# A change to a kernel

A Trainium2 kernel in raw Bass. Each change is traced through the code before it is run; then its result is given, and at the end why.

## The inputs

From the reference program:

~~~python
D_MODEL = 1024
BATCH = 1
SEQ = 512
DEPTH = 2
BLOCK_Q = 128
EPS = 1e-6
SB_HEADS = 8
SB_HEAD_DIM = 64
MLA_HEADS = 8
MLA_Q_LORA = 256
MLA_KV_LORA = 128
MLA_NOPE = 64
MLA_ROPE = 32
MLA_V = 64
ROPE_THETA = 10000.0
DSA_HEADS = 8
DSA_HEAD_DIM = 64
IDX_HEADS = 8
IDX_DIM = 32
TOPK_MAX = 256
REL_BUCKETS = 32
REL_MAX_DIST = 128
N_BRANCH = 3
BRANCH_WIDTH = 512
IN_SIZES = (SB_HEADS * SB_HEAD_DIM, SB_HEADS * SB_HEAD_DIM, SB_HEADS * SB_HEAD_DIM,
            MLA_Q_LORA, MLA_KV_LORA, MLA_ROPE,
            DSA_HEADS * DSA_HEAD_DIM, DSA_HEAD_DIM, DSA_HEAD_DIM,
            IDX_HEADS * IDX_DIM, IDX_DIM, IDX_HEADS,
            BRANCH_WIDTH, BRANCH_WIDTH, BRANCH_WIDTH,
            N_BRANCH * D_MODEL)
D_IN = sum(IN_SIZES)
kernel_name = 'hybrid_sb_mla_dsa_gated_block'
_gather_rows = jax.vmap(lambda a, i: a[i])
_drawn_inputs = setup_inputs
def setup_inputs(seed: int = 0) -> dict:
    key = jax.random.key(seed)
    ks = jax.random.split(key, 17)
    f32 = jnp.float32
    def nrm(k, shape, scale):
        return jax.random.normal(k, shape, f32) * scale
    def gain(k, shape):
        return 1.0 + 0.02 * jax.random.normal(k, shape, f32)
    x = jax.random.normal(ks[0], (BATCH, SEQ, D_MODEL), f32)
    offset = jax.random.randint(ks[1], (BATCH, 1), 0, 1024, dtype=jnp.int32)
    positions = offset + jnp.arange(SEQ, dtype=jnp.int32)[None, :]
    return {
        'x': x,
        'positions': positions,
        'norm_g': gain(ks[2], (DEPTH, D_MODEL)),
        'w_in': nrm(ks[3], (DEPTH, D_MODEL, D_IN), D_MODEL ** -0.5),
        'mla_q_norm_g': gain(ks[4], (DEPTH, MLA_Q_LORA)),
        'mla_kv_norm_g': gain(ks[5], (DEPTH, MLA_KV_LORA)),
        'mla_w_uq': nrm(ks[6], (DEPTH, MLA_Q_LORA, MLA_HEADS * (MLA_NOPE + MLA_ROPE)), MLA_Q_LORA ** -0.5),
        'mla_w_ukv': nrm(ks[7], (DEPTH, MLA_KV_LORA, MLA_HEADS * (MLA_NOPE + MLA_V)), MLA_KV_LORA ** -0.5),
        'mla_q_g': gain(ks[8], (DEPTH, MLA_NOPE + MLA_ROPE)),
        'mla_k_g': gain(ks[9], (DEPTH, MLA_NOPE + MLA_ROPE)),
        'dsa_q_g': gain(ks[10], (DEPTH, DSA_HEAD_DIM)),
        'dsa_k_g': gain(ks[11], (DEPTH, DSA_HEAD_DIM)),
        'rel_bias': nrm(ks[12], (REL_BUCKETS, DSA_HEADS), 0.5),
        'gate_b': nrm(ks[13], (DEPTH, N_BRANCH, D_MODEL), 0.02),
        'w_branch': nrm(ks[14], (DEPTH, N_BRANCH, BRANCH_WIDTH, D_MODEL), BRANCH_WIDTH ** -0.5),
        'w_out': nrm(ks[15], (DEPTH, D_MODEL, D_MODEL), D_MODEL ** -0.5),
    }
def setup_inputs(seed=0):
    import zlib
    import numpy as np
    out = dict(_drawn_inputs(seed))
    spreads = {}
    factors = {'norm_g': 3.956,
     'mla_q_norm_g': 8.0,
     'mla_kv_norm_g': 8.0,
     'mla_q_g': 8.0,
     'mla_k_g': 8.0,
     'dsa_q_g': 8.0,
     'dsa_k_g': 8.0,
     'gate_b': 8.0}
    for name, (base, spread) in spreads.items():
        noise = np.random.default_rng([zlib.crc32(name.encode()), seed]).standard_normal(out[name].shape)
        drawn = base * np.exp(spread * noise) if base else spread * noise
        out[name] = __import__('jax').numpy.asarray(drawn.astype(out[name].dtype))
    for name, factor in factors.items():
        out[name] = (out[name] * factor).astype(out[name].dtype)
    return out
~~~

## The kernel

This version passes the check below. Parts that the changes do not touch are left out, as marked.

~~~python
from contextlib import ExitStack
import math
import numpy as np
import concourse.bass as bass
from concourse import mybir
ALU = mybir.AluOpType
ACT = mybir.ActivationFunctionType
F32 = mybir.dt.float32
F32R = mybir.dt.float32r
BF16 = mybir.dt.bfloat16
I32 = mybir.dt.int32
AX_X = mybir.AxisListType.X
P = 128
D = 1024
S = 512
# ... lines 16 to 29 left out
SIZES = dict(sa_q=512, sa_k=512, sa_v=512, c_q=Q_LORA, c_kv=KV_LORA, k_pe=ROPE, ds_q=512, ds_k=HD,
# ... lines 31 to 75 left out
N_MATS = 8
def slab_plan():
    plan = ["small", "ix_q", "sa_q0", "sa_k0", "sa_v0", "sa_v1",
            "ckv_dsk", "sa_q1", "ds_q0", "sa_k1", "c_q", "ds_q1", "uq", "ukv"]
    for n in range(3):
        plan += [f"z{n}_0", f"z{n}_1"]
        for half in range(2):
            plan += [f"g{n}_{2 * half}", f"g{n}_{2 * half + 1}", f"up{n}_{half}"]
    plan += [f"out{c}_{j}" for c in range(2) for j in range(2)]
    return plan
SLABS = slab_plan()
NS = len(SLABS)
SLAB_NO = {n: i for i, n in enumerate(SLABS)}
RAW, RING = 2, 2
INDEX_UNITS = [(h, t) for h in range(HEADS) for t in range(1, ST)]
N_STICK = HEADS * ST
# ... lines 92 to 101 stand in the diff
FILL_SPLIT = {"ds_q0": 5, "sa_k1": 7, "c_q": 13, "ds_q1": 17, "uq": 21, "ukv": 27}
CQ_SPLIT = 24
SEQ = (2, 3, 0, 1)
FIRST_LOADS = 10
BIAS_OUT = 4
N_GAINS = 7
class Signal:
    def __init__(self, sem, name, known):
        self.sem, self.name, self.known = sem, name, known
        self.n, self.events = 0, {}
    def tick(self, *event, by=1):
        self.n += by
        self.events[event] = self.n
        return self.sem, by
    def at(self, *event):
        return self.sem, self.known[self.name][event] if self.name in self.known else 1
def build(nc, x, positions, norm_g, w_in, q_norm_g, kv_norm_g, w_uq, w_ukv, mla_q_g, mla_k_g,
# ... lines 119 to 121 left out
    with ctx:
# ... lines 123 to 130 left out
        def place(name, shape, dt, at=None):
            size = int(np.prod(shape[1:])) * (2 if dt == BF16 else 4)
            size = (size + 31) // 32 * 32
            if at is None:
                at = cursor[0]
                cursor[0] += size
                assert cursor[0] <= base + arena_bytes, (name, cursor[0] - base)
            return nc.alloc_sbuf_tensor_at(name, shape, dt, offset=at), at + size
        def sb(name, shape, dt=F32):
            return place(name, shape, dt)[0]
# ... lines 141 to 168 left out
        sa_q_at = cursor[0]
        sa_q = sb("sa_q", [P, 4, S])
        sa_k = sb("sa_k", [P, 4, S])
# ... lines 172 to 174 left out
        q_head = place("q_head", [P, 2, S], F32, sa_q_at)[0]
        q_rs = place("q_rs", [P, S], F32, sa_q_at + 2 * tile_bytes)[0]
        k_head = place("k_head", [P, 2, S], F32, sa_q_at + 4 * tile_bytes)[0]
        v_b = place("v_b", [P, ST, BW], F32, sa_v_at)[0]
        y_dsa = place("y_dsa", [P, 4, S], F32, sa_v_at)[0]
# ... lines 180 to 184 left out
        bias = place("bias", [P, 2, STRIPS], F32, lora_at)[0]
# ... lines 186 to 191 left out
        soft, at = place("soft", [P, 3, S], F32, tmp_at)
        sp, at = place("sp", [P, 2, STRIPS], F32, at)
        gain_row = place("gain_row", [P, D], F32, at)[0]
        stick_a, end = place("stick_a", [P, 2, S], F32, at)
        probs, at = place("probs", [P, PR, S], F32, tmp_at)
        probs_t, at = place("probs_t", [P, PTR, S], F32, at)
        ix_q_hi, at = place("ix_q_hi", [P, 2, S], F32R, tmp_at)
        ix_q_lo, at = place("ix_q_lo", [P, 2, S], F32R, at)
        ix_k, at = place("ix_k_parts", [P, S], F32R, at)
        ix_relu, at = place("ix_relu", [P, 3, S], F32, at)
        assert at <= end, at - end
        ix_q = place("ix_q_parts", [P, HEADS, S], F32R, y_at)[0]
        cursor[0] = end
        assert cursor[0] <= base + arena_bytes, cursor[0] - base
        br_hi, at = place("br_hi", [P, 4, S], F32R, u_at)
        br_lo, at = place("br_lo", [P, 4, S], F32R, at)
        merged, at = place("merged", [P, KT, S], F32, at)
        assert at <= sa_v_at, (at, sa_v_at)
        gate, at = place("gate", [P, 4, S], F32, sa_v_at + 4 * S * 4)
# ... lines 211 to 216 stand in the diff
        pos_i = place("pos_i", [P, S], I32, sa_q_at)[0]
        pos_f = place("pos_f", [P, S], F32, sa_q_at + 2048)[0]
        edge = place("edge", [P, P], F32, sa_q_at + 4096)[0]
        step = place("step", [P, 4, P // 4], F32, sa_q_at + 8192)[0]
        step_f = place("step_w", [P, 32], F32, sa_q_at + 10240)[0]
        prev_f = place("prev_w", [P, 32], F32, sa_q_at + 11264)[0]
        reach = place("reach", [P, 8, S], F32, y_at)[0]
        bias_out = place("bias_out", [P, BIAS_OUT, S], F32, sa_v_at + 6 * S * 4)[0]
        take_f = place("take_f", [P, 2 * P], F32, sa_q_at + 12288)[0]
        ang = place("ang", [P, S], F32, sa_q_at + 16384)[0]
        turns = place("turns", [P, S], F32, sa_q_at + 18432)[0]
        bank = [ctx.enter_context(nc.psum_tensor(f"bank{i}", [P, S], F32)) for i in range(8)]
        NORM, Y = 6, 7
        consts_in = signal("consts_in")
        pos_in = signal("pos_in")
        x_in = signal("x_in")
# ... lines 233 to 242 left out
        dve_split = signal("dve_split")
        hi_ready = signal("hi_ready")
# ... lines 245 to 250 left out
        dense = signal("dense")
        act_evac = signal("act_evac")
# ... lines 253 to 280 left out
        gate_sig = signal("gate_sig")
        branch = signal("branch")
# ... lines 283 to 291 left out
        cleared = ctx.enter_context(nc.semaphore("cleared"))
        numbers = sorted(s.sem.num for s in signals.values())
        assert numbers == list(range(numbers[0], numbers[-1] + 1))
        def clear_signals(e):
            e.sem_clear(arrived)
            e.sem_clear(range(numbers[0], numbers[-1] + 1))
        def meet(e, n):
            e.drain().then_inc(arrived, 1)
            e.wait_ge(cleared, n)
        dense_tiles = (["ix_k", "k_pe"] + [f"nat{s}" for s in range(ST)] + ["ix_q0", "ix_q1"]
                       + ["sa_q0", "sa_q1", "sa_k0", "sa_k1"] + [FILL[i] for i in sorted(FILL)]
                       + [f"{a}{h}" for h in range(HEADS) for a in ("qh", "kh")])
        for n in range(3):
            dense_tiles += [f"z{n}_{m}" for m in range(4)]
            for half in range(2):
                dense_tiles += [f"g{n}_{4 * half + m}" for m in range(4)]
        TILE = {t: i for i, t in enumerate(dense_tiles)}
# ... lines 309 to 315 stand in the diff
            if tile.startswith("z"):
                return branch, tile + "z"
            return dve_evac, tile
# ... lines 319 to 324 stand in the diff
            if n and m == 0:
                e.wait_ge(*up_done.at(8 * n - 1))
            e.copy(br_hi[:, m, :], yt).then_inc(*merged_hi.tick("br", n, m))
        def lo_signal(name):
            return dve_split if name in DVE_SLABS else raw_used
        def on_pool(g):
            return g % 8 == 7
        def reach_of(e, g, ready):
            w = P * (g // 32 + 1)
            if g >= 8:
                e.wait_ge(*bias_mm.at(g - 8))
            e.tensor_scalar(reach[:, g % 8, 0:w], pos_f[:, 0:w], edge[:, g:g + 1], 1.0, ALU.is_le, ALU.mult
                            ).then_inc(*ready.tick(g))
        block = ctx.enter_context(nc.Block())
        @block.sync
        def _(sp_eng):
            e = sp_eng
            def pieces(name, l):
                slot = raw[:, SLAB_NO[name] % RAW, :]
# ... lines 344 to 383 left out
            def load_first(l, i):
                if i == 0:
                    e.dma_start(gain_row[:], norm_g[bass.ds(l, 1), :].to_broadcast([P, D])).then_inc(first_in[0], 16)
                for dst, src in pieces(SLABS[i], l):
                    e.dma_start(dst, src).then_inc(first_in[i], 16)
            def first_loaded(e):
                e.wait_ge(first_in[1], 16 * len(pieces(SLABS[1], 0)))
# ... lines 391 to 415 left out
            with e.Fori(0, DEPTH) as l:
                def load(name):
                    if SLAB_NO[name] >= 2 * RAW:
                        last = SLABS[SLAB_NO[name] - RAW]
                        e.wait_ge(*lo_signal(last).at(last))
                    elif name == SLABS[RAW + 1]:
                        e.wait_ge(*raw_used.at(SLABS[1]))
                    for dst, src in pieces(name, l):
                        e.dma_start(dst, src).then_inc(*raw_in[SLAB_NO[name] % RAW].tick(name, by=16))
                for name in SLABS[RAW:SLAB_NO["ukv"] + 1]:
                    load(name)
                load("z0_0")
                load("z0_1")
                for h in range(HEADS):
                    if h >= 2:
                        e.wait_ge(*row_max.at(N_SOFT // 2 + 4 * (h - 2) + ST - 1))
                    else:
                        e.wait_ge(*dense.at(f"kh{HEADS - 1}"))
# ... lines 434 to 437 left out
                for name in SLABS[SLAB_NO["z0_1"] + 1:]:
                    load(name)
                for i in range(RAW):
                    e.wait_ge(*raw_used.at(SLABS[NS - RAW + i]))
# ... lines 442 to 456 left out
        def last_use(name):
            if name == "small":
                return dense, (f"nat{ST - 1}",)
            if name.startswith("sa_v"):
                return dense, ("sa_v", int(name[-1]), ST - 1)
            if name == "ckv_dsk":
                return dense, ("ds_k",)
            if name in ("ix_q", "c_q"):
                return dense, (f"{name}1",)
            if name == "uq":
                return dense, (f"qh{HEADS - 1}",)
            if name == "ukv":
                return dense, (f"kh{HEADS - 1}",)
# ... lines 470 to 473 left out
            if name[0] in "zg":
                return dense, (f"{name[0]}{name[1]}_{2 * int(name[3]) + 1}",)
            return dense, (f"{name[:-1]}{2 * int(name[-1]) + 1}",)
        def gated(u):
            return (merge, ("sum", u)) if u < KT else (up_gated, (u,))
        def wait_ring_slot(e, name):
            s = SLAB_NO[name]
            if s >= RING:
                sig, event = last_use(SLABS[s - RING])
                e.wait_ge(*sig.at(*event))
        def split_hi(e, name, part=None):
            s, n = SLAB_NO[name], slab_size(name)
# ... lines 486 to 489 left out
            e.copy(w_hi[:, s % RING, a:b], raw[:, s % RAW, a:b]).then_inc(*hi_ready.tick(name, part or 0))
        def split_lo(e, name, part=None):
            s, n = SLAB_NO[name], slab_size(name)
# ... lines 493 to 503 left out
        def copy_parts(e, h):
            e.wait_ge(*ix_taken.at(h))
            copy = e.copy if h % 2 == 0 else e.tensor_copy
            copy(ix_q[:, h, :], bank[6 + h % 2][:, :]).then_inc(*ix_parts[h % 2].tick(h))
        @block.tensor
        def _(pe):
# ... lines 510 to 521 left out
            with pe.Fori(0, DEPTH) as l:
                def use(name):
                    pe.wait_ge(*lo_signal(name).at(name))
# ... lines 525 to 537 left out
                def project(tile, name, a, m, width=2 * P, part=None):
                    b = bank[TILE[tile] % 2] if part == 1 else tile_bank(tile)
                    ks = range(KT) if part is None else range(part * KT // 2, (part + 1) * KT // 2)
                    return three(b[0:m, :], [(hslab(name, k, a, a + m, True, width), hslab(name, k, a, a + m, False, width),
                                              h_hi[:, k, :], h_lo[:, k, :]) for k in ks], start=not part, stop=part != 0)
# ... lines 543 to 549 left out
                project("ix_k", "small", 0, P, SLAB).then_inc(*dense.tick("ix_k"))
                project("k_pe", "small", P, P, SLAB).then_inc(*dense.tick("k_pe"))
                for s in range(ST):
# ... lines 553 to 556 left out
                    mm.then_inc(*dense.tick(f"nat{s}"))
                use("ix_q")
                for j in range(2):
                    project(f"ix_q{j}", "ix_q", j * P, P).then_inc(*dense.tick(f"ix_q{j}"))
# ... lines 561 to 578 left out
                use("sa_q0")
                project("sa_q0", "sa_q0", 0, P, part=0)
                take_heads((2, 3))
                index_scores(0)
                project("sa_q0", "sa_q0", 0, P, part=1).then_inc(*dense.tick("sa_q0"))
                index_scores(1)
                take_heads((4, 5))
                project("sa_q1", "sa_q0", P, P, part=0)
                index_scores(2)
                take_heads((6, 7))
                project("sa_q1", "sa_q0", P, P, part=1).then_inc(*dense.tick("sa_q1"))
                index_scores(3)
                use("sa_k0")
                project("sa_k0", "sa_k0", 0, P, part=0)
                index_scores(4)
                project("sa_k0", "sa_k0", 0, P, part=1).then_inc(*dense.tick("sa_k0"))
                index_scores(5)
                project("sa_k1", "sa_k0", P, P).then_inc(*dense.tick("sa_k1"))
                pe.wait_ge(*ix_relu_done.at(len(INDEX_UNITS) - 1))
                for j in range(2):
                    use(f"sa_v{j}")
                    for s in range(ST):
# ... lines 601 to 605 left out
                        mm.then_inc(*dense.tick("sa_v", j, s))
                pe.wait_ge(*act_evac.at("sa_k1"))
                units = [(h, kt) for h in range(HEADS) for kt in reversed(range(ST))]
                place_of = {"c_kv": ("ckv_dsk", 0), "ds_k": ("ckv_dsk", P), "c_q0": ("c_q", 0), "c_q1": ("c_q", P)}
                for part in ("sa_q", "sa_k", "ds_q"):
# ... lines 611 to 615 left out
                def z_of(u):
                    h, kt = units[u]
                    b, w, r = bank[2 + u % 4], S - kt * P, slice(HD * (h % 2), HD * (h % 2) + HD)
                    if kt == ST - 1 and h in (4, 6):
                        pe.wait_ge(*act_evac.at(f"sa_k{h // 2}"))
                        pe.wait_ge(*act_evac.at(f"sa_q{h // 2}"))
                    if u >= 4:
                        pe.wait_ge(*stick_prob.at(u - 4))
                    elif u < 4:
                        pe.wait_ge(*act_evac.at("sa_v", u))
                    pe.matmul(b[:, 0:w], sa_k[r, h // 2, kt * P:(kt + 1) * P], sa_q[r, h // 2, kt * P:S],
# ... lines 627 to 648 left out
                uq = [w[:, SLAB_NO["uq"] % RING, 0:16 * P].rearrange("p (c h n) -> p c h n", c=2, h=HEADS) for w in (w_hi, w_lo)]
                ukv = [w[:, SLAB_NO["ukv"] % RING, 0:HEADS * P].rearrange("p (h n) -> p h n", h=HEADS) for w in (w_hi, w_lo)]
                def values_b(s):
                    b = t_bank(s)
                    q = slice(s * P, (s + 1) * P)
                    if s >= T_RING:
                        pe.wait_ge(*act_evac.at(f"v_b{s - T_RING}"))
                    else:
                        pe.wait_ge(*stick_prob.at(N_STICK - 1))
                    three(b[:, :], [(ckv_hi[:, q], ckv_lo[:, q], ukv[0][:, :, NOPE:P], ukv[1][:, :, NOPE:P])]
                          ).then_inc(*dense.tick(f"v_b{s}"))
                def prep_q(h):
                    if h == 0:
                        use("uq")
                        pe.wait_ge(*pool_work.at("c_q1lo"))
                    b = tile_bank(f"qh{h}")
                    three(b[:, :], [(uq[0][:, c, h, :], uq[1][:, c, h, :], cq_hi[:, c, :], cq_lo[:, c, :]) for c in range(2)]
                          ).then_inc(*dense.tick(f"qh{h}"))
                def prep_k(h):
                    if h == 0:
                        use("ukv")
                    b = tile_bank(f"kh{h}")
                    three(b[0:NOPE, :], [(ukv[0][:, h, 0:NOPE], ukv[1][:, h, 0:NOPE], ckv_hi[:, :], ckv_lo[:, :])]
                          ).then_inc(*dense.tick(f"kh{h}"))
                def norm_q(h):
                    pe.wait_ge(*act_evac.at(f"qh{h}sq"))
                    norm(f"qh{h}", first_qk, q_sq)
                def norm_k(h):
                    pe.wait_ge(*act_evac.at(f"kh{h}sq"))
                    pe.wait_ge(*act_evac.at(f"qh{h}ln"))
                    norm(f"kh{h}", ones, k_sq, k=QK)
                for i in range(len(units) + 3):
# ... lines 681 to 693 left out
                    if FILL.get(i - 2) in NORMED:
                        tile = FILL[i - 2]
                        pe.wait_ge(*act_evac.at(tile + "sq"))
# ... lines 697 to 702 left out
                    if i in FILL:
                        tile = FILL[i]
                        name, a = place_of[tile]
                        if a == 0:
                            use(name)
                        project(tile, name, a, P).then_inc(*dense.tick(tile))
# ... lines 709 to 743 left out
                def t_of(u):
# ... lines 745 to 748 left out
                    else:
                        pe.wait_ge(*act_evac.at(f"v_b{ST - T_RING + u}"))
# ... lines 751 to 766 left out
                for i in range(N_SOFT + AV_LAG):
                    if i < N_SOFT:
# ... lines 769 to 771 left out
                                pe.wait_ge(*y_out["stick"].at(3))
                            values_b(2 * i)
                            values_b(2 * i + 1)
                        br, h, t = soft_units[i]
                        if br == "mla" and h + 1 < HEADS:
                            if t == 0:
                                prep_k(h + 1)
                            if t == 2 and h + 2 < HEADS:
                                prep_q(h + 2)
                    if 0 <= i - T_LAG < N_SOFT:
                        t_of(i - T_LAG)
                    if i < N_SOFT and br == "mla" and h + 1 < HEADS:
                        if i == 0:
                            norm_q(1)
                        if t == 1:
                            norm_k(h + 1)
                        if t == 3 and h + 2 < HEADS:
# ... lines 789 to 797 stand in the diff
                    for half in range(2):
                        for m in range(4):
                            if m % 2 == 0:
                                use(f"g{n}_{2 * half + m // 2}")
                            project(f"g{n}_{4 * half + m}", f"g{n}_{2 * half + m // 2}", (m % 2) * P, P
                                    ).then_inc(*dense.tick(f"g{n}_{4 * half + m}"))
                        use(f"up{n}_{half}")
                        for m in range(4):
                            if n == 0 and half == 0 and m == 0:
                                pe.wait_ge(*y_out["dsa"].at(3))
                                pe.wait_ge(*row_max.at(N_SOFT - 1))
                            if ups >= 2:
                                sig, event = gated(ups - 2)
                                pe.wait_ge(*sig.at(*event))
                            if half == 0 and m == 0:
                                pe.wait_ge(*branch.at(f"z{n}_3lo"))
                            name = f"up{n}_{half}"
# ... lines 815 to 818 left out
                for c in range(2):
                    for j in range(2):
                        use(f"out{c}_{j}")
                        if c == 0:
                            pe.wait_ge(*merge.at("lo", 4 * j + 3))
                        for s in SEQ:
# ... lines 825 to 829 left out
                            name = f"out{c}_{j}"
# ... lines 831 to 836 left out
        def _(e):
# ... lines 838 to 847 left out
            def first_hi(e, setup=False):
# ... lines 849 to 851 left out
                n = slab_size(SLABS[0])
                e.copy(w_hi[:, 0, 0:n], raw[:, 0, 0:n]).then_inc(*(setup_stat if setup else x_stat).tick("first_hi"))
# ... lines 854 to 875 left out
            for G in range(S // 16):
# ... lines 877 to 889 left out
                e.copy(bias_out[:, G % BIAS_OUT, 0:w], bank[G % 8][:, 0:w]).then_inc(*bias_evac.tick(G))
            meet(e, 1)
            with e.Fori(0, DEPTH) as l:
                def hi(s, part=None):
                    split_hi(e, SLABS[s], part)
                hi(1)
                for i in range(2 * ST):
                    s, j = i // 2, i % 2
                    e.wait_ge(*x_turned.at(i))
                    e.copy(h_hi[:, 4 * j:4 * j + 4, s * P:(s + 1) * P],
                           bank[i][:, :].rearrange("p (k q) -> p k q", k=4)).then_inc(*h_hi_done.tick(i))
                e.wait_ge(*dense.at("k_pe"))
                e.activation(k_sq[64:96, :], dbank("k_pe")[64:96, :], ACT.Square).then_inc(*act_evac.tick("k_pe"))
                hi(2)
                def copy_sa(part, j):
                    e.wait_ge(*dense.at(f"{part}{j}"))
                    dst = sa_q if part == "sa_q" else sa_k
                    e.copy(dst[:, j, :], dbank(f"{part}{j}")[:, :]).then_inc(*act_evac.tick(f"{part}{j}"))
# ... lines 908 to 919 left out
                copy_sa("sa_q", 0)
# ... lines 921 to 924 left out
                copy_sa("sa_q", 1)
# ... lines 926 to 928 left out
                copy_sa("sa_k", 0)
                index_relus(5)
                copy_sa("sa_k", 1)
                hi(5)
                hi(6)
                for s in range(ST):
                    e.wait_ge(*dense.at("sa_v", 1, s))
                    e.copy(sa_v[:, s, :], bank[2 + s][:, :]).then_inc(*act_evac.tick("sa_v", s))
                hi(7)
                def rs_of(tile, n, dst, scale=1.0):
                    e.wait_ge(*norm_sum.at(tile))
                    e.activation(dst, bank[NORM][:, :], ACT.Ln, bias=stat[:, 60:61], scale=1.0 / n
                                 ).then_inc(*act_evac.tick(tile + "ln"))
                    e.wait_ge(*act_evac.at(tile + "ln"))
                    b = 0.0 if scale == 1.0 else stat[:, 61:62] if scale == HD ** -0.5 else stat[:, 62:63]
                    e.activation(dst, dst, ACT.Exp, scale=-0.5, bias=b).then_inc(*act_evac.tick(tile + "rs"))
                def sq_q(h):
                    e.wait_ge(*dense.at(f"qh{h}"))
                    e.wait_ge(*norm_sum.at(f"qh{h - 1}" if h else "ds_q3"))
                    e.activation(q_sq[:, :], dbank(f"qh{h}")[:, :], ACT.Square).then_inc(*act_evac.tick(f"qh{h}sq"))
                def sq_k(h):
                    e.wait_ge(*dense.at(f"kh{h}"))
                    if h:
                        e.wait_ge(*norm_sum.at(f"kh{h - 1}"))
                    e.activation(k_sq[0:NOPE, :], dbank(f"kh{h}")[0:NOPE, :], ACT.Square).then_inc(*act_evac.tick(f"kh{h}sq"))
# ... lines 954 to 965 left out
                for i in range(len(units) + 5):
# ... lines 967 to 981 left out
                    if i == CQ_SPLIT:
                        for c in range(2):
                            e.wait_ge(*dve_evac.at(f"c_q{c}"))
                            e.copy(cq_hi[:, c, :], cq_out[c][:, :]).then_inc(*act_evac.tick(f"cq_hi{c}"))
                    tile = FILL.get(i - 1)
                    if tile in NORMED:
                        if tile == "ds_q2":
                            e.wait_ge(*pool_work.at("c_q1lo"))
                        e.wait_ge(*dense.at(tile))
# ... lines 991 to 993 left out
                        e.activation(norm_sq[:, :], dbank(tile)[:, :], ACT.Square).then_inc(*act_evac.tick(tile + "sq"))
# ... lines 995 to 1016 left out
                    if i == 4:
                        e.wait_ge(*dve_evac.at("c_kv"))
                        e.copy(ckv_hi[:, :], norm_out[:, :]).then_inc(*act_evac.tick("ckv_hi"))
# ... lines 1020 to 1028 left out
                for i in range(N_SOFT + AV_LAG + 1):
                    u = i - AV_LAG - 1
                    if 0 <= u and u % 8 == 7:
# ... lines 1032 to 1034 left out
                        e.copy(dst, bank[Y][:, :]).then_inc(*y_out["mla" if pair < 4 else "dsa"].tick(pair % 4))
                    if i < N_SOFT:
                        br, h, t = soft_units[i]
                        exp_of(i)
                        if i < 2:
                            for s in (2 * i, 2 * i + 1):
                                e.wait_ge(*dense.at(f"v_b{s}"))
                                e.copy(v_b[:, s, :], t_bank(s)[:, :]).then_inc(*act_evac.tick(f"v_b{s}"))
                        if br == "mla" and h + 1 < HEADS:
                            if i == 0:
                                rs_q(1)
                            if t == 0:
                                sq_k(h + 1)
                            if t == 1:
                                rs_k(h + 1)
                            if t == 2 and h + 2 < HEADS:
                                sq_q(h + 2)
                            if t == 3 and h + 2 < HEADS:
                                rs_q(h + 2)
                    u = i - T_LAG
                    if 0 <= u < N_SOFT and soft_units[u][0] == "dsa":
                        w = P * (soft_units[u][2] + 1)
                        e.wait_ge(*probs_turned.at(u))
                        e.wait_ge(*pv_done.at("soft", u - PTR))
# ... lines 1059 to 1075 stand in the diff
                            br_split(e, l, n, m - 1)
                    br_split(e, l, n, 3)
                    for half in range(2):
                        for m in range(4):
                            mm = 4 * half + m
                            e.wait_ge(*dense.at(f"g{n}_{mm}"))
                            g = 8 * n + mm
                            if g >= 4:
                                e.wait_ge(*merge.at("sum", g - 4))
                            e.activation(gate[:, m, :], dbank(f"g{n}_{mm}")[:, :], ACT.Sigmoid,
                                         bias=gain[:, N_GAINS + g:N_GAINS + 1 + g]).then_inc(*gate_sig.tick(f"g{n}_{mm}"))
                            if m % 2:
                                hi(nxt)
                                nxt += 1
                        if n == 2:
                            for m in range(4 * half, 4 * half + 4):
                                e.wait_ge(*merge.at("sum", 16 + m))
                                e.copy(m_hi[:, m, :], merged[:, m, :]).then_inc(*merged_hi.tick(m))
                        if nxt < NS:
                            hi(nxt)
                            nxt += 1
                e.preload_act_table_set("natural_log_exp_and_others")
                while nxt < NS:
                    hi(nxt)
                    nxt += 1
# ... lines 1101 to 1104 left out
        def _(e):
            def next_start(e, s, stats, mine):
                sq, r0, v, t, r = (stat[:, i + s:i + s + 1] for i in (0, 8, 24, 28, 12))
                e.wait_ge(*stats.at("rs", s))
                e.tensor_scalar(v, sq, 1.0 / D, EPS, ALU.mult, ALU.add).then_inc(*mine.tick("rms v", s))
                e.tensor_tensor(t, r0, r0, ALU.mult).then_inc(*mine.tick("rms t0", s))
                e.wait_ge(*mine.at("rms t0", s))
                e.tensor_tensor(t, t, v, ALU.mult).then_inc(*mine.tick("rms t1", s))
                e.wait_ge(*mine.at("rms t1", s))
                e.tensor_scalar(t, t, -0.5, 1.5, ALU.mult, ALU.add).then_inc(*mine.tick("rms t2", s))
                e.wait_ge(*mine.at("rms t2", s))
                e.tensor_tensor(r, r0, t, ALU.mult).then_inc(*mine.tick("rms r", s))
                e.wait_ge(*mine.at("rms r", s))
                e.wait_ge(first_in[0], 16 * FIRST_LOADS)
                e.scalar_tensor_tensor(xn[:, s, :], x_sb[:, s, :], r, gain_row[:, :], ALU.mult, ALU.mult)
            e.memset(step_f[:, :], 0.0).then_inc(*setup_dve.tick("z0"))
# ... lines 1121 to 1136 left out
            def angles(e):
                e.tensor_scalar(ang[hi_rows, :], pos_f[hi_rows, :], inv_freq[hi_rows, :], None, ALU.mult).then_inc(*setup_dve.tick("a0"))
# ... lines 1139 to 1143 left out
                e.tensor_scalar(stat[hi_rows, 58:59], phase[hi_rows, :], 1.0 / tau, None, ALU.mult).then_inc(*setup_dve.tick("ph"))
                e.wait_ge(*setup_dve.at("ph"))
                magic = 1.5 * 2.0 ** 23
                e.tensor_scalar(turns[hi_rows, :], ang[hi_rows, :], 1.0 / tau, stat[hi_rows, 58:59], ALU.mult, ALU.add).then_inc(*setup_dve.tick("t0"))
# ... lines 1148 to 1152 left out
                for i, c in enumerate((c1, c2, c3)):
                    e.scalar_tensor_tensor(ang[hi_rows, :], turns[hi_rows, :], -c, ang[hi_rows, :], ALU.mult, ALU.add
# ... lines 1155 to 1168 left out
            e.tensor_scalar(cos_sin[hi_rows, :], ang[hi_rows, :], sign[hi_rows, :], None, ALU.mult).then_inc(*setup_dve.tick("cs"))
# ... lines 1170 to 1172 left out
            with e.Fori(0, DEPTH) as l:
# ... lines 1174 to 1182 left out
                e.wait_ge(*dense.at("ix_k"))
                e.tensor_copy(ix_k[:, :], dbank("ix_k")[:, :]).then_inc(*dve_evac.tick("ix_k hi"))
                e.wait_ge(*dve_evac.at("ix_k hi"))
                low = slice(2 * IDX_DIM, P)
                e.tensor_tensor(ix_k[low, :], dbank("ix_k")[low, :], ix_k[low, :].bitcast(F32), ALU.subtract
                                ).then_inc(*dve_evac.tick("ix_k"))
                e.wait_ge(*act_evac.at("k_pe"))
                b = dbank("k_pe")
                e.scalar_tensor_tensor(k_rope[64:96, :], b[64:96, :], gain[64:96, 4:5], cos_sin[64:96, :],
                                       ALU.mult, ALU.mult).then_inc(*dve_evac.tick("kr0"))
                e.scalar_tensor_tensor(norm_out[64:96, :], b[96:P, :], gain[96:P, 4:5], cos_sin[96:P, :],
                                       ALU.mult, ALU.mult).then_inc(*dve_evac.tick("k_pe"))
# ... lines 1195 to 1197 left out
                for s in range(ST):
                    b = dbank(f"nat{s}")
                    e.wait_ge(*dense.at(f"nat{s}"))
                    e.tensor_copy(ds_v[:, s, :], b[:, 0:HD]).then_inc(*dve_evac.tick("dv", s))
                    e.tensor_scalar(ix_w[:, s, :], b[:, P:P + HEADS], HEADS ** -0.5, None, ALU.mult
                                    ).then_inc(*dve_evac.tick(f"nat{s}"))
                for j in range(2):
                    e.wait_ge(*dense.at(f"ix_q{j}"))
                    e.tensor_copy(ix_q_hi[:, j, :], dbank(f"ix_q{j}")[:, :]).then_inc(*dve_evac.tick(f"ix_q{j}hi"))
                    e.wait_ge(*dve_evac.at(f"ix_q{j}hi"))
                    e.tensor_tensor(ix_q_lo[:, j, :], dbank(f"ix_q{j}")[:, :], ix_q_hi[:, j, :].bitcast(F32), ALU.subtract
# ... lines 1209 to 1211 left out
                for u, (h, t) in enumerate(INDEX_UNITS):
# ... lines 1213 to 1217 left out
                    if h == 0:
                        e.tensor_scalar(dst, src, wt, None, ALU.mult).then_inc(*score_sum.tick(u))
                    else:
                        e.wait_ge(*score_sum.at(u - 3))
                        e.scalar_tensor_tensor(dst, src, wt, dst, ALU.mult, ALU.add).then_inc(*score_sum.tick(u))
# ... lines 1223 to 1238 left out
                def normed(tile, dst, rs):
                    g = gain_of.get(tile, 5)
                    e.scalar_tensor_tensor(dst, dbank(tile)[:, :], gain[:, g:g + 1], rs, ALU.mult, ALU.mult
                                           ).then_inc(*dve_evac.tick(tile))
                def head_q(h):
                    e.wait_ge(*act_evac.at(f"qh{h}rs"))
                    if h >= 2:
                        e.wait_ge(*logits.at(4 * (h - 2) + 3))
                    e.scalar_tensor_tensor(q_head[:, h % 2, :], dbank(f"qh{h}")[:, :], gain[:, 3:4], q_rs[:, :],
                                           ALU.mult, ALU.mult).then_inc(*dve_evac.tick(f"qh{h}"))
                    e.wait_ge(*dve_evac.at(f"qh{h}"))
                    qr = q_head[64:P, h % 2, :]
                    e.tensor_tensor(qr, qr, cos_sin[64:P, :], ALU.mult).then_inc(*dve_evac.tick(f"qh{h}rope"))
                def head_k(h):
                    e.wait_ge(*act_evac.at(f"kh{h}rs"))
                    if h >= 2:
                        e.wait_ge(*logits.at(4 * (h - 2) + 3))
                    e.scalar_tensor_tensor(k_head[0:NOPE, h % 2, :], dbank(f"kh{h}")[0:NOPE, :], gain[0:NOPE, 4:5],
                                           k_rs[0:NOPE, :], ALU.mult, ALU.mult).then_inc(*dve_evac.tick(f"kh{h}"))
                for i in range(len(units) + 5):
# ... lines 1259 to 1262 left out
                    if 0 <= i - 1 < len(units):
# ... lines 1264 to 1269 left out
                        e.scalar_tensor_tensor(sp[:, h % 2, SOFF[kt]:SOFF[kt] + w], bank[2 + u % 4][:, 0:w], STICK_SCALE,
                                               soft[:, u % 3, 0:w], ALU.mult, ALU.max).then_inc(*stick_sp.tick(u))
                    if i < len(units):
# ... lines 1273 to 1276 left out
                        e.tensor_scalar(soft[:, i % 3, 0:w], bank[2 + i % 4][:, 0:w], STICK_SCALE, CLIP, ALU.mult, ALU.min
# ... lines 1278 to 1289 left out
                    if tile in NORMED and tile != "c_q0":
                        e.wait_ge(*act_evac.at(tile + "rs"))
                        if tile == "c_kv":
                            normed(tile, norm_out[:, :], norm_rs[:, :])
                        elif tile == "ds_k":
                            normed(tile, ds_k[:, :], norm_rs[:, :])
                        elif tile == "c_q1":
                            normed("c_q0", cq_out[0][:, :], norm_rs[:, :])
                            normed("c_q1", cq_out[1][:, :], norm_rs[:, :])
                        else:
                            normed(tile, ds_q[:, int(tile[-1]), :], norm_rs[:, :])
                for t in range(1, ST):
                    r = slice(OFF[t], OFF[t] + P * (t + 1))
                    e.wait_ge(*topk.at("replace", TOPK // 8 - 1, t))
                    e.tensor_scalar(chosen[:, r], score[:, r], TAKEN, 1.0, ALU.is_equal, ALU.subtract
                                    ).then_inc(*topk.tick("chosen", t))
                def inverse(u):
                    e.wait_ge(*probs_exp.at(u))
# ... lines 1308 to 1314 stand in the diff
                        negated = stat[:, 16 + i % 4:17 + i % 4]
                        e.wait_ge(*logits.at(i))
                        if i >= 4:
                            e.wait_ge(*probs_exp.at(i - 4))
                        if br == "mla":
                            e.tensor_reduce(negated, s_bank(i)[:, 0:w], AX_X, ALU.max, negate=True
                                            ).then_inc(*row_max.tick(i))
                        else:
                            if t == 0:
                                e.wait_ge(*bias_in[h % 2].at(h))
                            e.wait_ge(*probs_turned.at(i - PR))
                            top = stat[:, 12 + i % 4:13 + i % 4]
                            e.tensor_tensor_reduce(out=probs[:, i % PR, 0:w], in0=s_bank(i)[:, 0:w],
                                                   in1=bias[:, h % 2, OFF[t]:OFF[t] + w], scale=1.0, scalar=TAKEN,
                                                   op0=ALU.add, op1=ALU.max, accum_out=top).then_inc(*row_max.tick("max", i))
                            e.wait_ge(*row_max.at("max", i))
                            e.tensor_scalar(negated, top, -1.0, None, ALU.mult).then_inc(*row_max.tick(i))
                    if 0 <= i - 1 < N_SOFT:
                        inverse(i - 1)
                    u = i - T_LAG
                    if 0 <= u < N_SOFT and soft_units[u][0] == "mla":
                        w = P * (soft_units[u][2] + 1)
                        e.wait_ge(*probs_turned.at(u))
                        if u >= PTR:
                            e.wait_ge(*pv_done.at("soft", u - PTR))
                        e.tensor_copy(probs_t[:, u % PTR, 0:w], t_bank(u)[:, 0:w]).then_inc(*probs_t_ready["mla"].tick(u))
                    if i - 1 in SPLIT_Z:
                        split_lo(e, *SPLIT_Z[i - 1])
                    if i < N_SOFT and br == "mla" and h + 1 < HEADS:
                        if t == (0 if h else 1):
                            head_q(h + 1)
                        if t == 2:
                            head_k(h + 1)
                ups = 0
                for n in range(3):
                    for m in range(4):
                        tile = f"z{n}_{m}"
# ... lines 1352 to 1358 stand in the diff
                        if n == 2 and m == 0:
                            e.wait_ge(*y_out["dsa"].at(3))
                        e.tensor_tensor(yt, yt, zs, ALU.mult).then_inc(*branch.tick(tile + "y"))
                        e.wait_ge(*merged_hi.at("br", n, m))
                        e.tensor_tensor(br_lo[:, m, :], yt, br_hi[:, m, :].bitcast(F32), ALU.subtract
                                        ).then_inc(*branch.tick(tile + "lo"))
                    for half in range(2):
                        for m in range(4 * half, 4 * half + 4):
                            e.wait_ge(*up_done.at(ups))
                            e.wait_ge(*gate_sig.at(f"g{n}_{m}"))
                            b = bank[2 + ups % 2]
                            if n == 0:
                                e.tensor_tensor(merged[:, m, :], gate[:, m % 4, :], b[:, :], ALU.mult).then_inc(*merge.tick("sum", ups))
                            else:
                                g = gate[:, m % 4, :]
                                e.tensor_tensor(g, g, b[:, :], ALU.mult).then_inc(*up_gated.tick(ups))
# ... lines 1375 to 1392 left out
        def _(e):
            def first_lo(e, stats):
                n = slab_size(SLABS[0])
# ... lines 1396 to 1404 left out
            with e.Fori(0, DEPTH) as l:
                def lo(s):
                    split_lo(e, SLABS[s])
# ... lines 1408 to 1418 left out
                for i in range(len(units) + 4):
# ... lines 1420 to 1432 left out
                    if i == 5:
                        e.wait_ge(*act_evac.at("ckv_hi"))
                        e.tensor_tensor(ckv_lo[:, :], norm_out[:, :], ckv_hi[:, :].bitcast(F32), ALU.subtract
                                        ).then_inc(*pool_work.tick("ckv_lo"))
                    if i == CQ_SPLIT + 1:
                        for c in range(2):
                            e.wait_ge(*act_evac.at(f"cq_hi{c}"))
                            e.tensor_tensor(cq_lo[:, c, :], cq_out[c][:, :], cq_hi[:, c, :].bitcast(F32), ALU.subtract
                                            ).then_inc(*pool_work.tick(f"c_q{c}lo"))
                def rope_k(h):
                    e.wait_ge(*act_evac.at(f"kh{h}rs"))
                    if h >= 2:
                        e.wait_ge(*logits.at(4 * (h - 2) + 3))
                    e.tensor_tensor(k_head[64:P, h % 2, :], k_rope[64:P, :], k_rs[64:P, :], ALU.mult
                                    ).then_inc(*pool_work.tick(f"kh{h}rope"))
                e.wait_ge(*prob_masked.at(N_STICK - 1))
                rope_k(0)
                e.wait_ge(*pool_work.at("kh0rope"))
                for i in range(N_SOFT + 1):
                    if i:
                        u = i - 1
                        w = P * (soft_units[u][2] + 1)
                        e.wait_ge(*row_inv.at(u))
                        e.tensor_scalar(probs[:, u % PR, 0:w], probs[:, u % PR, 0:w], stat[:, 24 + u % 4:25 + u % 4], 1.0,
                                        ALU.mult, ALU.mult).then_inc(*probs_normed.tick(u))
                    if i < N_SOFT:
                        br, h, t = soft_units[i]
                        if br == "mla" and h + 1 < HEADS and t == 2:
# ... lines 1461 to 1467 stand in the diff
    return {n: s.events for n, s in signals.items()}
_INS = ["x", "positions", "norm_g", "w_in", "mla_q_norm_g", "mla_kv_norm_g", "mla_w_uq", "mla_w_ukv",
        "mla_q_g", "mla_k_g", "dsa_q_g", "dsa_k_g", "rel_bias", "gate_b", "w_branch", "w_out"]
def program(nc, arrays, known):
    args = [nc.dram_tensor(n, a.shape, mybir.dt.from_np(a.dtype), kind="ExternalInput").ap() for n, a in arrays.items()]
    out = nc.dram_tensor("out_dram", (1, S, D), F32, kind="ExternalOutput").ap()
    bias_dram = nc.dram_tensor("bias_dram", (HEADS, S, S), F32).ap()
    return build(nc, *args, out, bias_dram, known)
def kernel(**inputs):
    import concourse.bacc as bacc
    from concourse.bass_utils import run_bass_kernel_spmd
    arrays = {f"in_{n}": np.ascontiguousarray(inputs[n]) for n in _INS}
    arrays["in_consts"] = constants()
    known = program(bacc.Bacc("TRN2", target_bir_lowering=False, num_devices=1), arrays, {})
    nc = bacc.Bacc("TRN2", target_bir_lowering=False, num_devices=1)
    program(nc, arrays, known)
    r = run_bass_kernel_spmd(nc, [arrays], core_ids=[0])
    return r.results[0]["out_dram"]
~~~

## The check

Each version is built for the chip and then run in the instruction-level simulator with its race detector on. The run must end, and the outputs must be finite and agree with the reference within bounds. A version can fail by a data race, a semaphore race, a deadlock, NaN or inf, wrong values, a read of memory that it has not written, or a refusal by the build. The simulator fills memory that was never written with NaN and refuses most reads of bytes that still belong to an earlier tile.

## Change 1, to the kernel above

~~~diff
--- before.py
+++ after.py
@@ -92,10 +92,13 @@
 N_SOFT = 2 * HEADS * ST
 S_RING, T_RING = 2, 2
 T_LAG, AV_LAG = 3, 5
-DVE_SLABS = SLABS[8:16]
+DVE_SLABS = SLABS[8:18]
 PR, PTR = 4, 4
 SPLIT_Z = {N_SOFT // 2 + 8: ("z0_0", 0), N_SOFT // 2 + 10: ("z0_0", 1),
-           N_SOFT // 2 + 12: ("z0_1", 0), N_SOFT // 2 + 14: ("z0_1", 1)}
+           N_SOFT // 2 + 12: ("z0_1", 0), N_SOFT // 2 + 14: ("z0_1", 1),
+           N_SOFT - 5: ("g0_0", 0), N_SOFT - 3: ("g0_0", 1),
+           N_SOFT - 1: ("g0_1", 0), N_SOFT + 1: ("g0_1", 1)}
+FILL_Z = {N_SOFT // 2 + 14: 0, N_SOFT // 2 + 17: 1, N_SOFT // 2 + 20: 2, N_SOFT // 2 + 23: 3}
 FILL = {1: "c_kv", 3: "sa_q2", 5: "ds_k", 7: "sa_q3", 9: "ds_q0", 11: "sa_k2", 13: "ds_q1", 15: "sa_k3",
         17: "c_q0", 20: "c_q1", 24: "ds_q2", 27: "ds_q3"}
 NORMED = [FILL[i] for i in sorted(FILL) if not FILL[i].startswith("sa")]
@@ -211,6 +214,7 @@
         z_sig, at = place("z_sig", [P, 2, S], F32, at)
         m_lo, at = place("m_lo", [P, KT, S], F32R, at)
         assert at <= base + arena_bytes, at - base
+        z_raw = place("z_raw", [P, 4, S], F32, sa_q_at)[0]
         xn = place("xn", [P, ST, D], F32, u_at)[0]
         x_sq = place("x_sq", [P, D], F32, sa_v_at + 4 * S * 4)[0]
         m_hi = place("m_hi", [P, KT, S], F32R, y_at)[0]
@@ -309,7 +313,7 @@
         def dbank(tile):
             return bank[TILE[tile] % 2]
         def reader(tile):
-            if tile.startswith(("sa_q", "sa_k")):
+            if tile.startswith(("sa_q", "sa_k", "z0")):
                 return act_evac, tile
             if tile.startswith("g"):
                 return gate_sig, tile
@@ -319,6 +323,8 @@
         def hslab(name, kt, a, b, hi=True, width=2 * P):
             t = w_hi if hi else w_lo
             return t[:, SLAB_NO[name] % RING, kt * width + a:kt * width + b]
+        def z_of_branch(n, m):
+            return z_raw[:, m, :] if n == 0 else dbank(f"z{n}_{m}")[:, :]
         def br_split(e, l, n, m):
             yt = (y[:, 4 * n + m, :] if n < 2 else y_dsa[:, m, :])
             e.wait_ge(*branch.at(f"z{n}_{m}y"))
@@ -789,9 +795,14 @@
                             norm_q(h + 2)
                     if 0 <= i - AV_LAG < N_SOFT:
                         av_of(i - AV_LAG)
+                    if i in FILL_Z:
+                        m = FILL_Z[i]
+                        if m % 2 == 0:
+                            use(f"z0_{m // 2}")
+                        project(f"z0_{m}", f"z0_{m // 2}", (m % 2) * P, P).then_inc(*dense.tick(f"z0_{m}"))
                 ups = 0
                 for n in range(3):
-                    for m in range(4):
+                    for m in range(4 if n else 0):
                         if m % 2 == 0:
                             use(f"z{n}_{m // 2}")
                         project(f"z{n}_{m}", f"z{n}_{m // 2}", (m % 2) * P, P).then_inc(*dense.tick(f"z{n}_{m}"))
@@ -1059,17 +1070,22 @@
                         e.copy(probs_t[:, u % PTR, 0:w], t_bank(u)[:, 0:w]).then_inc(*probs_t_ready["dsa"].tick(u))
                     if i in SPLIT_Z:
                         split_hi(e, *SPLIT_Z[i])
+                    if i - 1 in FILL_Z:
+                        m = FILL_Z[i - 1]
+                        e.wait_ge(*dense.at(f"z0_{m}"))
+                        e.copy(z_raw[:, m, :], dbank(f"z0_{m}")[:, :]).then_inc(*act_evac.tick(f"z0_{m}"))
                 e.preload_act_table_set("sigmoid_and_others")
                 ups = 0
-                nxt = SLAB_NO["z0_0"] + 2
+                nxt = SLAB_NO["z0_0"] + 4
                 for n in range(3):
                     for m in range(4):
-                        e.wait_ge(*dense.at(f"z{n}_{m}"))
+                        if n:
+                            e.wait_ge(*dense.at(f"z{n}_{m}"))
                         if 4 * n + m >= 2:
                             pn, pm = divmod(4 * n + m - 2, 4)
                             e.wait_ge(*branch.at(f"z{pn}_{pm}z"))
-                        e.activation(z_sig[:, m % 2, :], dbank(f"z{n}_{m}")[:, :], ACT.Sigmoid).then_inc(*gate_sig.tick("z", n, m))
-                        if m % 2:
+                        e.activation(z_sig[:, m % 2, :], z_of_branch(n, m), ACT.Sigmoid).then_inc(*gate_sig.tick("z", n, m))
+                        if m % 2 and n:
                             hi(nxt)
                             nxt += 1
                         if m:
@@ -1308,7 +1324,7 @@
                     if u >= 4:
                         e.wait_ge(*probs_normed.at(u - 4))
                     e.reciprocal(stat[:, 24 + u % 4:25 + u % 4], stat[:, 20 + u % 4:21 + u % 4]).then_inc(*row_inv.tick(u))
-                for i in range(N_SOFT + T_LAG):
+                for i in range(N_SOFT + T_LAG + 2):
                     if i < N_SOFT:
                         br, h, t = soft_units[i]
                         w = P * (t + 1)
@@ -1352,7 +1368,7 @@
                         e.wait_ge(*gate_sig.at("z", n, m))
                         zs = z_sig[:, m % 2, :]
                         yt = (y[:, 4 * n + m, :] if n < 2 else y_dsa[:, m, :])
-                        e.tensor_tensor(zs, zs, dbank(tile)[:, :], ALU.mult).then_inc(*branch.tick(tile + "z"))
+                        e.tensor_tensor(zs, zs, z_of_branch(n, m), ALU.mult).then_inc(*branch.tick(tile + "z"))
                         e.wait_ge(*branch.at(tile + "z"))
                         if n == 0 and m == 0:
                             e.wait_ge(*y_out["mla"].at(3))
@@ -1461,7 +1477,7 @@
                             e.wait_ge(*probs_normed.at(i - 1))
                             rope_k(h + 1)
                             e.wait_ge(*pool_work.at(f"kh{h + 1}rope"))
-                for s in range(SLAB_NO["z0_1"] + 1, NS):
+                for s in range(SLAB_NO["g0_1"] + 1, NS):
                     lo(s)
                 first_lo(e, x_stat)
                 meet(e, l + 2)
~~~

### Trace

1. Hunks in order.
   - `DVE_SLABS` grows to `SLABS[8:18]`. `SPLIT_Z` gains g0_0 and g0_1. `FILL_Z` is new.
   - `z_raw` is placed at `sa_q_at`, `[P,4,S]` F32, 8192 bytes per partition.
   - `reader` of "z0" becomes `act_evac`; `z_of_branch` picks z_raw or dbank.
   - PE projects the four z0 tiles inside the soft loop, and none for n == 0 later.
   - ACT copies them to z_raw, starts `nxt` 4 slabs on, and skips `hi` and the dense wait for n == 0.
   - The DVE soft loop gains 2 trips, its product reads `z_of_branch`, and Pool's `lo` starts after g0_1.

2. Slab numbers: ukv 13, z0_0 14, z0_1 15, g0_0 16, g0_1 17, up0_0 18, g0_2 19. `DVE_SLABS` therefore covers exactly 16 and 17 in addition. N_SOFT = 2*8*4 = 64. `SPLIT_Z` keys are 40, 42, 44, 46, then 59, 61, 63, 65. `FILL_Z` keys are 46, 49, 52, 55.

3. Is each slab split once per engine? ACT runs `range(70)`, so it meets 59..65; then `nxt` = 18. In n = 0, half 0 takes 18, 19 and 20, and half 1 takes 21, 22 and 23. The old code took 16 and 17 in the z loop and then 18, so later slabs keep their places. DVE tests `i - 1 in SPLIT_Z`, hence i = 60, 62, 64, 66; the loop is now 69 trips. The extra trips give u = 64 and 65, excluded by `u < N_SOFT`, and `inverse` is excluded by its guard. Pool starts at 18. No slab is missed or doubled.

4. Does every consumer follow the moved signal? `lo_signal` gives `dve_split` for g0_0 and g0_1; both `use` and the sync `load` of slabs 18 and 19 call it. The body of `split_lo` is left out; the parts already work for z0_0 with the same arguments.

5. Ring slots. Slab 16 goes to slot 0 and `wait_ring_slot` waits on `last_use("z0_0")`, which is dense "z0_1", issued by PE at i = 49. ACT wants it at i = 59. Slab 17 waits for dense "z0_3" from PE i = 55, wanted at i = 63. Neither wait reaches forward. Slab 18's hi waits for dense "g0_1", called after ACT has consumed gate g0_1. Pool's lo(18) reuses the w_lo slot that DVE wrote; hi_ready of 18 comes after that dense value, which comes after PE's reads.

6. Could the raw loads deadlock? The sync queue loads g0_0 only after its bias loop, whose last wait is `row_max.at(32 + 4*5 + 3)` = row_max 55. ACT blocks on g0_0 first at i = 59, DVE at i = 60. Row 55 needs logits(55) and probs_turned(51), all before those trips. PE i = 55 also has its z0_3 project, which needs z0_1 lo from DVE i = 47. The load of g0_1 waits z0_1's lo, likewise early. ACT may stall, but no cycle closes.

7. PE trip 46, m = 0: `use("z0_0")` needs DVE trip 43, which needs ACT's split at 42 and logits(43). PE has issued those. Middle trip 52, m = 2: `use("z0_1")` needs DVE trip 47 after ACT trip 46, whose work needs only PE trips up to 47. Last trip 55: bank free by the copy of z0_1 on ACT trip 50. The ACT copies at 47, 50, 53, 56 wait on dense values from PE one trip earlier. All close.

8. PSUM banks. Tiles before z0_0: 2+4+2+4+12+16 = 40, so z0_0..3 take banks 0, 1, 0, 1. The preceding users are qh7 (38) and kh7 (39), evacuated by DVE in trips before 32. `tile_bank`'s body is left out; the `reader` hunk supplies what it needs: g0_0 (44) reuses bank 0 after z0_2's ACT copy. DVE no longer reads the PSUM tile for z0, so `act_evac` names the only reader. Could the soft phase itself use banks 0 and 1? The mla half already runs `prep_q`/`prep_k` there between logits, and the up matmuls on banks 2 and 3 wait for `row_max.at(N_SOFT - 1)`, placing the scores there.

9. What lies under z_raw? q_head covers bytes 0..4096 and q_rs starts at 2*tile_bytes, with k_head at 4*tile_bytes. With 2048-byte tiles k_head starts at 8192, just past z_raw. The shown tenants serve mla, units 0..31. The first ACT copy is at trip 47, after `exp_of(47)`, behind row_max and thus logits of that unit; PE has finished mla logits, and those had needed DVE's head_q and Pool's rope_k. The WAR closes.

10. Who overwrites z_raw before its reads after the loop? br_hi, br_lo and merged total 8192+8192+16384 = 32768 from `u_at`, with the assert `at <= sa_v_at`. If sa_v directly follows sa_k, sa_v_at is sa_q_at + 16384, so br_lo ends at or below sa_q_at and only merged can cover z_raw. The lines fixing sa_v_at are left out. DVE writes merged[:, 0] for n = 0 after all four z products on its own queue and after gate_sig "g0_0", which ACT issues after its four sigmoids. The overlap is harmless. gate starts at `sa_v_at + 4 * S * 4`, apart.

11. ACT's sigmoid reads z_raw written by ACT, without a direct wait: `if n:` removed the dense wait. Is the read after write ordered? The z0_3 copy is on trip 56. ACT then issues exp_of(57), whose tick probs_exp(57) DVE awaits before row_max 61, and ACT's exp_of(61) follows that. ScalarE's queue is strict FIFO by the Trainium skill's PSUM page, so a later ACT completion covers the copy. All four copies are covered by such chains before the first sigmoid.

12. DVE's product reads z_raw after `gate_sig.at("z", n, m)`, an ACT tick issued after the copy. Operands are F32 SBUF from partition 0 on both inputs, legal and in the same quadrant. The ACT copy reads PSUM and writes F32 SBUF, also legal.

13. Semaphore counts: dense is ticked by PE alone and act_evac by ACT alone, in program order; dve_split by DVE alone. The events are recorded anew at build. `branch` still ticks "z0_mz", which ACT awaits for m - 2. The removed dense wait for n == 0 is replaced by the wait on the copy.

14. Values: z0 uses h_hi and h_lo, needed by the later gates as well, and the copy in F32 is exact relative to the PSUM sum. The numbers should stay unchanged.

15. The riskiest access is the ACT write to z_raw over the mla head buffers; row_max from logits closes it, with the merged overlap closed by gate_sig. Remaining doubt lies in left-out placements and the indirect ACT ordering. The forecast is that the version passes.

Verdict before the run: it passes the check (chance of passing: 83 in 100).

### Result

The version passed the check.

## Why change 1 passed

A near version failed with a data race:

~~~text
RaceCondition: Single-core race (core 0)
READ(w_hi_63) without proper synchronization with prior op WRITE(w_hi_63) which is Activation instruction #420, but this READ is only synchronized with Activation instructions through #417.
Prior Instruction I-5349 : ACT TensorCopy out=[dt.float32r@w_hi_63_set+3136:[[4224, 128], [1, 1024]]] in=[dt.float32@raw_62_set+3136:[[4224, 128], [1, 1024]]]  update:S[hi_ready]++1
Current Instruction I-7757 :  PL TensorTensor wait:S[hi_ready]>=26 out=[dt.float32r@w_lo_64_set+2112:[[4224, 128], [1, 2048]]] in=[dt.float32@raw_62_set+2112:[[4224, 128], [1, 2048]], dt.float32@w_hi_63_set+2112:[[4224, 128], [1, 2048]]] op=AluOpType.subtract  update:S[dve_split]++1
~~~

From that version to this one:

~~~diff
--- before.py
+++ after.py
@@ -1478,5 +1478,5 @@
                             rope_k(h + 1)
                             e.wait_ge(*pool_work.at(f"kh{h + 1}rope"))
-                for s in range(SLAB_NO["z0_1"] + 1, NS):
+                for s in range(SLAB_NO["g0_1"] + 1, NS):
                     lo(s)
                 first_lo(e, x_stat)
~~~

The easiest place to break is the handover of slabs g0_0 and g0_1 (numbers 16 and 17) from Pool to DVE. `SPLIT_Z` now makes ACT write each in two parts, and DVE makes their low parts where `i - 1 in SPLIT_Z`. `DVE_SLABS = SLABS[8:18]` only makes `dve_split` their signal; in the near version Pool ticks it too. The line that keeps this right is Pool's `for s in range(SLAB_NO["g0_1"] + 1, NS):`, which starts Pool at slab 18.

The near version started at `SLAB_NO["z0_1"] + 1`, slab 16, so Pool also split g0_0 and g0_1 whole. The message shows the second. Pool I-7757 reads 2048 elements of `w_hi` from offset 2112, which is slot 1. ACT I-5349 writes the last 1024 of them, from 3136. Pool's `wait:S[hi_ready]>=26` covers ACT only through #417, while the write is #420.

That fits `hi_ready.tick(name, part or 0)`: a whole-slab wait likely names part 0, and part 1 ticks later, on ACT trip 65. g0_0 likely escaped the report because its parts come on trips 59 and 61, before the exp of unit 63 that Pool's last scaling follows. The rule comes from the message: a read must be synchronized with the prior write. Here DVE splits these slabs part by part after ACT's trips, on i = 60, 62, 64 and 66.

The trace in hindsight. The forecast was right. Step 3 decided it: DVE gets trips 60, 62, 64 and 66, Pool starts at 18, and "No slab is missed or doubled". It did not trace what a doubled slab would break, namely a whole-slab wait against two-part writes.

Step 9 is false in "The shown tenants serve mla, units 0..31". `sa_q` itself is placed at `sa_q_at` and fills the same 8192 bytes for the stick branch, and `pos_i`, `pos_f` and `edge` lie there during setup. Those uses precede the soft loop, or precede `meet(e, 1)`.

Steps 4, 8, 9, 10 and 11 leaned on left-out bodies or placements (`split_lo`, `tile_bank`, `sa_v_at`, `exp_of`). The pass settles these doubts for the simulator only; a run on a chip is not run.

To carry over. When a slab's split moves to another engine and is cut into parts, check that the old engine's loop skips it, since a whole-slab wait can be met by the first part alone.
